# A change to a kernel

A Trainium2 kernel in raw Bass. Each change is traced through the code before it is run; then its result is given, and at the end why.

## The inputs

From the reference program:

~~~python
D_MODEL = 2048
BATCH = 1
SEQ = 256
DEPTH = 1
PLE_DIM = 256
EPS = 1e-6
N_HEADS_MLA = 16
Q_LORA = 512
KV_LORA = 512
QK_NOPE = 128
QK_ROPE = 64
V_DIM = 128
QK_DIM = QK_NOPE + QK_ROPE
ROPE_THETA = 10000.0
Q_BLOCK = 128
SSM_EXPAND = 2
D_INNER = SSM_EXPAND * D_MODEL
SSM_HEADDIM = 64
N_HEADS_SSM = D_INNER // SSM_HEADDIM
SSM_GROUPS = 8
HEADS_PER_GROUP = N_HEADS_SSM // SSM_GROUPS
D_STATE = 128
CONV_WIDTH = 4
CHUNK = 256
CONV_DIM = D_INNER + 2 * SSM_GROUPS * D_STATE
D_FF = ((8 * D_MODEL // 3 + 255) // 256) * 256
IN_SPLITS = (Q_LORA, KV_LORA, QK_ROPE, D_INNER, CONV_DIM, N_HEADS_SSM, D_MODEL, D_MODEL)
D_IN_PROJ = Q_LORA + KV_LORA + QK_ROPE + D_INNER + CONV_DIM + N_HEADS_SSM + 2 * D_MODEL
kernel_name = "hybrid_mla_ssd_gated_block"
~~~

The reference program's inputs, by name, type and shape:

~~~text
x: float32 [1, 256, 2048]
p: float32 [1, 1, 256, 256]
positions: int32 [1, 256]
mix_norm_pre: float32 [1, 2048]
mix_norm_post: float32 [1, 2048]
w_in: float32 [1, 2048, 15488]
q_norm: float32 [1, 512]
w_uq: float32 [1, 512, 3072]
kv_norm: float32 [1, 512]
w_ukv: float32 [1, 512, 4096]
conv_w: float32 [1, 4, 6144]
conv_b: float32 [1, 6144]
dt_bias: float32 [1, 64]
a_log: float32 [1, 64]
d_skip: float32 [1, 64]
ssm_norm: float32 [1, 4096]
w_attn_o: float32 [1, 2048, 2048]
w_ssm_o: float32 [1, 4096, 2048]
w_out: float32 [1, 2048, 2048]
ffn_norm_pre: float32 [1, 2048]
ffn_norm_post: float32 [1, 2048]
w_gate: float32 [1, 2048, 5632]
w_up: float32 [1, 2048, 5632]
w_down: float32 [1, 5632, 2048]
ple_norm_pre: float32 [1, 2048]
ple_norm_post: float32 [1, 2048]
w_ple_gate: float32 [1, 2048, 2048]
w_ple: float32 [1, 256, 2048]
~~~

## The kernel

This version passes the check below. Parts that the changes do not touch are left out, as marked.

~~~python
from contextlib import ExitStack
import numpy as np
import concourse.bass as bass
from concourse import mybir
F32 = mybir.dt.float32
F32R = mybir.dt.float32r
I32 = mybir.dt.int32
ALU = mybir.AluOpType
ACT = mybir.ActivationFunctionType
D_MODEL, SEQ, PLE_DIM, EPS = 2048, 256, 256, 1e-6
HEADS, Q_LORA, KV_LORA, NOPE, ROPE, VDIM = 16, 512, 512, 128, 64, 128
QK = NOPE + ROPE
SCALE = float(QK) ** -0.5
THETA = 10000.0
D_INNER, GROUPS, STATE, PDIM = 4096, 8, 128, 64
HEADS_SSM = D_INNER // PDIM
# ... lines 17 to 23 left out
C_X = C_Z + D_INNER
C_B = C_X + D_INNER
C_DT = C_X + CONV_DIM
C_GA = C_DT + HEADS_SSM
C_GS = C_GA + D_MODEL
P = 128
KT = D_MODEL // P
NEG = -1.0e30
# ... lines 32 to 38 stand in the diff
    "at": (4, 8),
    "ao": (8, 8),
    "wo": (8, 4),
# ... lines 42 to 60 left out
def build(nc, x, p_in, positions, mix_norm_pre, mix_norm_post, w_in, q_norm, w_uq, kv_norm, w_ukv,
# ... lines 62 to 64 left out
    V, S, T = nc.vector, nc.scalar, nc.tensor
# ... lines 66 to 74 left out
    END = H0 + 16384
# ... lines 76 to 86 left out
    cst = const("cst", [P, 384])
    ident, tri, ones, tri_ones = cst[:, 0:128], cst[:, 128:256], cst[:, 256:384], cst[:, 128:384]
# ... lines 89 to 97 left out
    kr, r_q, r_kv = keep[:, 0, :], keep[:, 1, :], keep[:, 2, :]
# ... lines 99 to 103 left out
    raw = at("raw", [P, RING, CHUNK], RAW0)
    whi = at("whi", [P, RING, CHUNK], HI0, F32R)
    wlo = at("wlo", [P, RING, CHUNK], LO0, F32R)
    u = at("u", [P, KT, 2, SEQ], U0, F32R)
    g = at("g", [P, 44, 2, SEQ], G0, F32R)
    m = at("m", [P, KT, SEQ], T0)
# ... lines 110 to 120 stand in the diff
    dsk = prep("dsk", [P, HEADS_SSM])
    d_xb, d_e, d_r, d_s, d_s2, d_q, da = (prep(n, [P, 2, HEADS_SSM])
                                          for n in ("d_xb", "d_e", "d_r", "d_s", "d_s2", "d_q", "da"))
    cumt = prep("cumt", [HEADS_SSM, SEQ])
    ssm = region(T0, END)
    acc_q = ssm("acc_q", [P, 2, SEQ])
    rs = ssm("rs", [P, 3, SEQ])
# ... lines 128 to 172 left out
    psum = nc.alloc_psum_tensor("acc", [P, 8, 512], F32)
    def bank(b):
        return psum[:, b, :]
# ... lines 176 to 180 left out
    def sem(name):
        if name not in names:
            names[name] = nc.alloc_semaphore(name)
        return names[name]
    raw_in = [sem(f"raw_in{i}") for i in range(RING)]
    w_in4 = w_in.rearrange("(q t p) n -> q p t n", t=4, p=P)
# ... lines 187 to 193 left out
    w_dn = w_down.rearrange("(t p) n -> p t n", p=P)
    w_pg4 = w_ple_gate.rearrange("(q t p) n -> q p t n", t=4, p=P)
# ... lines 196 to 206 stand in the diff
            if q == 0:
                return [w_in4[k][:, :, ds(it * STATE + first, STATE)] for first in (C_B, C_B + GROUPS * STATE)]
            first_col = {1: C_X, 2: C_X + 256, 3: C_Z, 4: C_Z + 256}[q]
            return [w_in4[k][:, :, ds(it * 512 + first_col, 256)]]
        if phase == "cq":
            q, k = divmod(c, 4)
            return [w_in4[k][:, :, 256 * q:256 * q + 256]]
        if phase == "so":
            if c < 4:
                return [w_in4[c][:, :, ds(it * 256 + C_GS, 256)]]
            return [w_so4[c - 4][:, :, ds(it * 256, 256)]]
        if phase == "at":
            if c < 2:
                return [w_uq2[c][:, :, ds(it * (2 * QK) + first, n)]
                        for first, n in ((0, NOPE), (QK, NOPE), (NOPE, ROPE), (QK + NOPE, ROPE))]
            return [w_ukv4[:, :, ds(it * 512 + 256 * hd + NOPE * (c - 2), NOPE)] for hd in range(2)]
        if phase == "ao":
            if c < 4:
                return [w_in4[c][:, :, ds(it * 256 + C_GA, 256)]]
            return [w_ao4[c - 4][:, :, ds(it * 256, 256)]]
        if phase == "wo":
            q, k = divmod(c, 4)
            return [w_wo4[k][:, :, ds(it * 512 + 256 * q, 256)]]
        if phase == "ff":
            return [(w_g4 if c < 4 else w_u4)[c % 4][:, :, ds(it * 256, 256)]]
        if phase == "dn":
            q, k = divmod(c, 12)
            return [w_dn[:, DN_AT[k]:DN_AT[k] + DN_KT[k], ds(it * 512 + 256 * q, 256)]]
        if phase == "pl":
            return [w_pl2[:, :, 512 * c:512 * c + 512]]
# ... lines 237 to 244 stand in the diff
        if phase == "dn":
            return DN_KT[c % 12] * 256
# ... lines 247 to 253 stand in the diff
        n = n + GROUPS
        if phase == "cq" or phase == "so":
            return n
        more = 3 if c % RING < 2 else 1
        return n + more * (it + 1) if phase == "at" else n + more * PHASES["at"][1]
    ctx = ExitStack()
    block = ctx.enter_context(nc.Block())
    @block.sync
# ... lines 262 to 271 stand in the diff
        sp.dma_start(rows[0:48, 1, :], conv_b.rearrange("(t p) -> t p", p=P)).then_inc(sem("rows_in"), 16)
        sp.dma_start(rows[48:80, 1, :], ssm_norm.rearrange("(t p) -> t p", p=P)).then_inc(sem("rows_in"), 16)
        for i in range(2):
            sp.dma_start(rows[0:96, 2 + i, :],
                         conv_w[2 * i:2 * i + 2, :].rearrange("a (t p) -> (a t) p", p=P)) \
                .then_inc(sem("rows_in"), 16)
# ... lines 278 to 287 stand in the diff
                o = 0
                for src in parts:
# ... lines 290 to 297 stand in the diff
                with sp.Fori(first, its) as it:
                    for c_ in range(per):
                        load(it, c_)
        out_view = out.rearrange("(b p) d -> p b d", p=P)
        for q in range(4):
            sp.wait_ge(sem("ot_ready"), 2 * q + 2)
            sp.dma_start(out_view[:, :, 512 * q:512 * q + 512],
                         ot[:, :, 512 * q:512 * q + 512]).then_inc(sem("out_done"), 16)
        sp.wait_ge(sem("out_done"), 64)
    @block.gpsimd
    def _(pool):
# ... lines 309 to 321 left out
        pool.wait_ge(sem("ssm_lo"), GROUPS + CREDIT["ssm_lo"])
# ... lines 323 to 331 left out
    def _(pe):
        for name, n in CREDIT.items():
            pe.sem_inc(sem(name), n)
        def mm3(o, wh, wl, xh, xl, start, stop):
            T.matmul(o, wh, xh, start=start, stop=False, skip_group_check=True)
            T.matmul(o, wh, xl, start=False, stop=False, skip_group_check=True)
            return T.matmul(o, wl, xh, start=False, stop=stop, skip_group_check=True)
        def begin(phase, it, c):
            pe.wait_ge(sem("lo_ready"), num(phase, it, c) + 1)
        def ring(c, n):
            slot = c % RING
            return (whi[:, slot, :].rearrange("p (t n) -> p t n", n=n),
                    wlo[:, slot, :].rearrange("p (t n) -> p t n", n=n))
        def chunk(phase, it, c, banks, src, kts, start, stop, cols=256):
            begin(phase, it, c)
            wh, wl = ring(c, cols)
            for i, b in enumerate(banks):
                for j, kt in enumerate(kts):
                    if phase in ("ff", "dn"):
                        T.matmul(bank(b), wh[:, j, i * P:i * P + P], src[:, kt, :, :].rearrange("p a s -> p (a s)"),
                                 start=start and j == 0, stop=False, skip_group_check=True)
                        last = T.matmul(bank(b)[:, 0:SEQ], wl[:, j, i * P:i * P + P], src[:, kt, 0, :],
                                        start=False, stop=stop and j == len(kts) - 1, skip_group_check=True)
                        continue
                    last = mm3(bank(b)[:, 0:SEQ], wh[:, j, i * P:i * P + P], wl[:, j, i * P:i * P + P],
                               src[:, kt, 0, :], src[:, kt, 1, :],
                               start and j == 0, stop and j == len(kts) - 1)
            last.then_inc(sem("chunk_done"), 1)
        def group(phase, it, c0, banks, src, k0=0, n=4, after=None):
            for i in range(n):
# ... lines 362 to 367 stand in the diff
        for i, n in enumerate((V_KEEP, 80, 96, 96)):
# ... lines 369 to 388 stand in the diff
                last = mm3(bank(0)[:, 0:SEQ], wh[:, j, :], wl[:, j, :], u[:, kt, 0, :], u[:, kt, 1, :],
                           kt == 0, kt == KT - 1)
            last.then_inc(sem("chunk_done"), 1)
# ... lines 392 to 398 stand in the diff
            T.matmul(bank(6)[:, 0:64], tri, da[:, 0, :], start=True, stop=True)
            T.matmul(bank(6)[:, 64:128], ones, da[:, 0, :], start=True, stop=False)
            T.matmul(bank(6)[:, 64:128], tri, da[:, 1, :], start=False, stop=True).then_inc(sem("cum_mm"), 1)
            T.matmul(bank(7)[0:64, 0:SEQ], da[:, 0, :], tri_ones, start=True, stop=False)
            T.matmul(bank(7)[0:64, P:SEQ], da[:, 1, :], tri, start=False, stop=True).then_inc(sem("cum_mm"), 1)
        def ssd_step(it, c_):
# ... lines 405 to 409 left out
            if c_ in (0, 3):
                blk = c_ // 3
                if blk:
                    pe.wait_ge(sem("cbm_ev"), it)
                for t in range(4):
                    last = T.transpose(bank(7 - blk)[:, t * P:t * P + P], xs[:, t, blk * P:blk * P + P], ident)
                last.then_inc(sem("xtr_mm"), 1)
            if c_ in (5, 7, 9, 11):
# ... lines 418 to 425 left out
                T.matmul(bank(b)[:, 0:256], xdt[:, 0, p, 0:128], ea[:, 0:256], start=True, stop=False,
                         skip_group_check=True)
                T.matmul(bank(b)[:, 128:256], xdt[:, 1, p, 0:128], ea[:, 256:384], start=False, stop=False,
                         skip_group_check=True)
                T.matmul(bank(b)[:, 128:256], xdt[:, 1, p, 64:192], eb[:, 256:384], start=False, stop=False,
                         skip_group_check=True)
                T.matmul(bank(b)[:, 0:256], xdt[:, 0, p, 64:192], eb[:, 0:256], start=False, stop=True,
                             skip_group_check=True).then_inc(sem("y_mm"), 1)
            if c_ == 14:
                pe.wait_ge(sem("sq_ready"), it)
                for t in range(4):
                    last = T.matmul(bank(7)[:, 0:256], ones, sq[:, t, :], start=t == 0, stop=t == 3)
                last.then_inc(sem("ss_mm"), 1)
        def ssm_group(it):
            head = isinstance(it, int)
            for c_ in range(20):
                q, k = divmod(c_, 4)
                banks = ((4, 5), (0, 1), (2, 3), (0, 1), (2, 3))[q]
                if k == 0:
                    if q == 0 and not head:
# ... lines 446 to 462 stand in the diff
        ssm_group(0)
        with pe.Fori(1, GROUPS) as it:
            ssm_group(it)
        for c_ in range(16):
            q, k = divmod(c_, 4)
            banks = ((4, 5), (0, 1), (2, 3), (4, 5))[q]
            if k == 0 and q == 0:
                pe.wait_ge(sem("conv_done"), GROUPS * 6 - 4)
            if k == 0 and q in (1, 2):
                pe.wait_ge(sem("z_act"), GROUPS)
# ... lines 473 to 476 left out
        def so_iter(it, after=None):
# ... lines 478 to 480 left out
            if isinstance(it, int):
                pe.wait_ge(sem("ssm_lo"), GROUPS + CREDIT["ssm_lo"])
            group("so", it, 4, (2, 3), g, n=8)
        def norms_qkv(i):
            if i == 3:
                pe.wait_ge(sem("accq"), ACCQ[4])
                for k in range(2):
                    pe.wait_ge(sem("ms"), GROUPS)
# ... lines 489 to 495 left out
        T.matmul(bank(4)[:, SEQ:2 * SEQ], dupk, kr[0:64, :], start=True, stop=True).then_inc(sem("krot_mm"), 1)
        pe.wait_ge(sem("rkv_ready"), 1)
        for blk in range(2):
            last = T.transpose(bank(5)[:, blk * P:blk * P + P], r_kv[:, blk * P:blk * P + P], ident)
        last.then_inc(sem("rkvt_mm"), 1)
        with pe.Fori(1, 8) as it:
            so_iter(it)
        def attn_rot(it):
# ... lines 504 to 508 left out
            T.matmul(bank(6)[:, 0:SEQ], rotm, qp[:, :], start=True, stop=True).then_inc(sem("rot_mm"), 1)
        def attn_scores(it):
# ... lines 511 to 516 left out
            for hd in range(2):
                for q, o, n in ((0, 0, 128), (1, 128, 256)):
                    t = slice(q * P, q * P + P)
                    T.matmul(bank(4 + hd)[:, o:o + n], qn[:, hd, t], kn[:, hd, 0:n], start=True, stop=False)
                    last = T.matmul(bank(4 + hd)[:, o:o + n], qr[:, hd, t], kpe[:, 0:n], start=False, stop=True)
                last.then_inc(sem("scores_mm"), 1)
        def attn_turn(it):
            for hd in range(2):
# ... lines 525 to 530 left out
                for j in range(3):
                    last = T.transpose(bank(6 + hd)[:, j * P:j * P + P], sc[:, hd, j * P:j * P + P], ident)
                last.then_inc(sem("pt_mm"), 1)
        def attn_values(it):
# ... lines 535 to 541 left out
            last.then_inc(sem("av_mm"), 1)
# ... lines 543 to 594 left out
        for c_ in range(4):
# ... lines 596 to 599 left out
        def ao_iter(it, after=None):
# ... lines 601 to 624 left out
        def two_groups(phase, it, src, k0, free, after=None, gate=None):
# ... lines 626 to 634 left out
        def in_turns(phase, step):
            for c_ in range(8):
                k, q = divmod(c_, 2)
                if q == 0:
                    for j in (2 * k, 2 * k + 1):
# ... lines 640 to 644 left out
                        last.then_inc(sem("hss_mm"), 1)
                    pe.wait_ge(sem("u_lo"), KT * (step + 1) + 4 * k + 4)
# ... lines 647 to 649 left out
        def x_again(c_):
            if c_ in (0, 1, 4, 5):
# ... lines 652 to 655 left out
                for b in (4 + 2 * (i % 2), 5 + 2 * (i % 2)):
# ... lines 657 to 659 left out
                    for k in range(2):
                        for blk in range(2):
                            last = T.transpose(bank(b)[:, k * SEQ + blk * P:k * SEQ + blk * P + P],
                                               x_tok2[:, blk, (kt + k) * P:(kt + k) * P + P], ident)
                    last.then_inc(sem("ht_mm"), 1)
# ... lines 665 to 667 left out
        def ss_total(phase, acc, sq_t, b):
# ... lines 669 to 672 left out
            for k in range(2):
                last = T.matmul(bank(b)[:, 0:SEQ], ones, sq_t[:, k, :], start=False, stop=k == 1,
                                skip_group_check=True)
            last.then_inc(sem("tot_mm"), 1)
# ... lines 677 to 689 left out
        def dn_iter(it):
            for c_ in range(24):
# ... lines 692 to 696 left out
                if isinstance(it, int) and c_ == 12:
                    pe.wait_ge(sem("p_in"), 16)
                    for i in range(2):
                        for blk in range(2):
                            last = T.transpose(bank(4)[:, i * SEQ + blk * P:i * SEQ + blk * P + P],
                                               p_tok[:, blk, i * P:i * P + P], ident)
                    last.then_inc(sem("pt8_mm"), 1)
# ... lines 704 to 712 left out
        for c_ in range(4):
# ... lines 714 to 727 left out
        for j in range(8):
# ... lines 729 to 731 left out
            for blk in range(2):
                for k in range(2):
                    last = T.transpose(bank(j)[:, blk * SEQ + k * P:blk * SEQ + k * P + P],
                                       h[:, 2 * j + k, blk * P:blk * P + P], ident)
# ... lines 736 to 745 stand in the diff
            act.wait_ge(sem("chunk_done"), num(phase, it, c_last) + 1)
        def rstd(src, tmp, name, n):
            act.wait_ge(sem(name + "_ms"), n)
# ... lines 749 to 761 stand in the diff
            for k in range(2):
# ... lines 763 to 772 stand in the diff
                                 scale=gp_main[:, 18 + t:19 + t], bias=gp_main[:, 24 + t:25 + t]) \
                                     .then_inc(sem("conv_acc"), 1)
# ... lines 775 to 781 stand in the diff
                conv_first(it, (4, 5), (4, 5))
            if c_ in (10, 14):
                i = (c_ - 10) // 4
                group_end("ssm", it, 7 + 4 * i)
                if not head:
                    act.wait_ge(sem("y_skip"), it * 4 + (2 * i - 2))
                conv_first(it, (2 * i, 2 * i + 1), (2 * i, 2 * i + 1))
            if c_ == 19:
                act.wait_ge(sem("conv_done"), it * 6 + 6)
                S.activation(xs[:, :, :], xs[:, :, :], ACT.Silu).then_inc(sem("xs_act"), 1)
        def ssm_side(it, c_):
            if c_ == 2:
                group_end("ssm", it - 1, 19)
                act.wait_ge(sem("ssm_lo"), it - 1 + CREDIT["ssm_lo"])
                S.activation(z[:, :, :], psum[:, 0:4, 0:SEQ], ACT.Silu).then_inc(sem("z_act"), 1)
            if c_ in (5, 6, 9, 11):
                p = (5, 6, 9, 11).index(c_)
# ... lines 799 to 801 left out
            if c_ == 14:
                act.wait_ge(sem("yz"), it * 4)
                S.activation(sq[:, :, :], z[:, :, :], ACT.Square).then_inc(sem("sq_ready"), 1)
            if c_ == 18:
# ... lines 806 to 808 left out
                S.activation(rs[:, 1, :], rs[:, 1, :], ACT.Exp, scale=-0.5).then_inc(sem("r0"), 1)
                act.wait_ge(sem("yn"), it * 4)
# ... lines 811 to 824 stand in the diff
        with act.Fori(1, GROUPS) as it:
            for c_ in range(20):
                split("ssm", it, c_)
                ssm_side(it, c_)
                ssm_main(it, c_)
        def split_c(q):
# ... lines 831 to 839 left out
            S.activation(sqc, psum[:, b:b + 2, 0:SEQ], ACT.Square).then_inc(sem("c_sq"), 1)
        for c_ in range(20):
# ... lines 842 to 849 left out
        for c_ in range(4, 12):
            split("so", 0, c_)
            if c_ == 5:
# ... lines 853 to 855 left out
                for k, r in ((0, r_q), (1, r_kv)):
                    act.wait_ge(sem("qkv_ln"), k + 1)
                    S.activation(r, r, ACT.Exp, scale=-0.5).then_inc(sem("qkv_r0"), 1)
            if c_ == 6:
                act.wait_ge(sem("ssm_lo"), GROUPS + CREDIT["ssm_lo"])
# ... lines 861 to 870 left out
        def attn_side(it, c_):
            later = not (isinstance(it, int) and it == 1)
            if c_ == 0 and later:
                for hd in range(2):
# ... lines 875 to 877 left out
                    S.activation(pt[:, hd, :], bank(6 + hd)[:, 0:384], ACT.Copy).then_inc(sem("pt_ev"), 1)
            if c_ == 1 and later:
                act.wait_ge(sem("av_mm"), it - 1)
                S.activation(g[:, bass.ds(it * 2 - 4, 2), 0, :], bank(7).rearrange("p (a s) -> p a s", a=2),
                             ACT.Copy).then_inc(sem("o_hi"), 1)
            if c_ == 3 and not (isinstance(it, int) and it > 8):
                for hd in range(2):
                    for q, o, n in ((0, 0, 128), (1, 128, 256)):
                        act.wait_ge(sem("smax"), it * 2 - 1 + hd)
                        S.activation(sc[:, hd, o:o + n], sc[:, hd, o:o + n], ACT.Exp,
                                     bias=nm[:, hd, q:q + 1], scale=SCALE,
                                     accum_out=ls[:, hd, q:q + 1]).then_inc(sem("pexp"), 1)
        for c_ in range(4):
            split("at", 0, c_)
        for c_ in range(4):
# ... lines 893 to 902 left out
        def ao_hi(it):
            act.wait_ge(sem("mixed"), it)
            S.activation(g[:, bass.ds(it * 2 + 14, 2), 0, :], prod[:, :, :], ACT.Copy).then_inc(sem("ao_hi"), 1)
        for c_ in range(8):
# ... lines 907 to 934 left out
        def h_copy(n):
            act.wait_ge(sem("ht_mm"), n + 1)
            b = (4, 5, 6, 7)[n % 4]
            S.activation(h[:, 2 * n:2 * n + 2, :], bank(b)[:, :], ACT.Copy).then_inc(sem("h_ev"), 1)
        for c_ in range(8):
# ... lines 940 to 947 left out
        for c_ in range(4):
# ... lines 949 to 973 left out
        def gate_half(it, c_last, b):
            group_end("ff", it, c_last)
            S.activation(gx[:, :, :], psum[:, b:b + 2, SEQ:2 * SEQ], ACT.Copy).then_inc(sem("gx_cp"), 1)
# ... lines 977 to 979 left out
        def ff_side(it, c_):
            if c_ == 2:
                group_end("ff", it - 1, 7)
                S.activation(ux[:, :, :], psum[:, 2:4, SEQ:2 * SEQ], ACT.Copy).then_inc(sem("ux_cp"), 1)
            if c_ == 3:
                act.wait_ge(sem("ff_prod"), it)
                S.activation(g[:, bass.ds(it * 2 - 2, 2), 0, :], fu[:, :, :], ACT.Copy).then_inc(sem("ff_hi"), 1)
# ... lines 987 to 990 left out
        for c_ in range(8):
# ... lines 992 to 1002 left out
        def dn_half(k, last_chunk, b):
            group_end("dn", *last_chunk)
            S.activation(dx[:, :, :], psum[:, b:b + 2, SEQ:2 * SEQ], ACT.Copy).then_inc(sem("dx_cp"), 1)
        def dn_square(k, tile):
            act.wait_ge(sem("dn_acc"), k + CREDIT["dn_acc"])
            act.wait_ge(sem("dn_cp"), k + 1 + CREDIT["dn_cp"])
            S.activation(sq_d[:, :, :], m[:, bass.ds(tile, 2), :], ACT.Square).then_inc(sem("dn_sq"), 1)
# ... lines 1010 to 1019 left out
        for c_ in range(24):
# ... lines 1021 to 1032 left out
        for c_ in range(4):
# ... lines 1034 to 1037 left out
        def ee_out(n):
            act.wait_ge(sem("chunk_done"), BASE["pl"] + n + 1)
            S.activation(ee[:, 4 * n:4 * n + 4, :], psum[:, 4:8, 0:SEQ], ACT.Copy).then_inc(sem("ee_ev"), 1)
# ... lines 1041 to 1050 left out
        def pg_side(k, last_chunk, b, c_, tile):
# ... lines 1052 to 1054 left out
            else:
                act.wait_ge(sem("pg_e"), k + 1)
                act.wait_ge(sem("pg_acc"), k + CREDIT["pg_acc"])
                S.activation(sq_n[:, 0, :, :], ee[:, bass.ds(tile, 2), :], ACT.Square).then_inc(sem("pg_sq"), 1)
# ... lines 1059 to 1063 left out
        for c_ in range(8):
# ... lines 1065 to 1076 left out
        rstd(keep[:, 0, :], keep[:, 1, :], "tot", 3)
        for j in range(8):
            act.wait_ge(sem("ot_mm"), j + 1)
            S.activation(ot[:, :, 2 * j * P:2 * j * P + 2 * P],
                             bank(j)[:, :].rearrange("p (b n) -> p b n", b=2), ACT.Copy) \
                                 .then_inc(sem("ot_ready"), 1)
# ... lines 1083 to 1089 stand in the diff
        def group_end(phase, it, c_last):
            dve.wait_ge(sem("chunk_done"), num(phase, it, c_last) + 1)
        def both(r):
            return r.unsqueeze(1).to_broadcast([P, 2, SEQ])
        steps = [0]
        def link(ins):
            steps[0] += 1
            ins.then_inc(sem("dve_step"), 1)
            dve.wait_ge(sem("dve_step"), steps[0])
        def newton(ms, r0, tmp, final, dst=None):
            link(V.tensor_tensor(tmp, r0, r0, ALU.mult))
            link(V.scalar_tensor_tensor(tmp, tmp, -0.5, ms, ALU.mult, ALU.mult))
            ins = V.scalar_tensor_tensor(tmp if dst is None else dst, tmp, 1.5, r0, ALU.add, ALU.mult)
            if final:
# ... lines 1104 to 1116 stand in the diff
        V.tensor_copy(pv[:, :], pv_all[:, 0:V_KEEP]).then_inc(sem("pv_kept"), 1)
        for b in range(8):
            dve.wait_ge(sem("u_hi"), 2 * b + 2)
            for k in range(2):
                kt = 2 * b + k
                V.scalar_tensor_tensor(u[:, kt, 1, :], bank(b)[:, k * SEQ:k * SEQ + SEQ],
# ... lines 1123 to 1130 stand in the diff
        V.tensor_copy(gp_taps[:, :, :, 0:4], taps[:, :, 0:32].rearrange("p a (g t) -> p a g t", t=4))
        for i in range(2):
            V.tensor_copy(gp_taps[:, :, :, 4 + i], taps[:, :, 32 + 8 * i:40 + 8 * i])
# ... lines 1134 to 1138 left out
        for i in range(2):
            half = slice(64 * i, 64 * i + 64)
            last = V.tensor_copy(gp_all[half, :, 34:38],
                                 dsk[half, :].rearrange("p (g t i) -> p g t i", t=4, i=2)[:, :, :, i])
            if i == 0:
                link(last)
        last.then_inc(sem("gp_all"), 1)
        dve.wait_ge(sem("gp_all"), 1)
# ... lines 1147 to 1153 stand in the diff
            link(V.tensor_scalar(d_r[:, :, :], d_e[:, :, :], 2.0, None, ALU.add))
            link(V.reciprocal(d_r[:, :, :], d_r[:, :, :]))
            link(V.tensor_tensor(d_s[:, :, :], d_e[:, :, :], d_r[:, :, :], ALU.mult))
            link(V.tensor_tensor(d_s2[:, :, :], d_s[:, :, :], d_s[:, :, :], ALU.mult))
            link(V.tensor_scalar(d_q[:, :, :], d_s2[:, :, :], 2.0 / 15, None, ALU.mult))
# ... lines 1159 to 1166 left out
        def conv_rest(it, pair, tiles, banks):
            for k, a in enumerate((2, 1, 0)):
                for i, (t, b) in enumerate(zip(tiles, banks)):
                    if k == 0:
                        dve.wait_ge(sem("conv_acc"), it * 6 + (2 * pair + i + 1))
                    else:
                        dve.wait_ge(sem("conv_tap"), it * 12 + (4 * pair + 2 * (k - 1) + i + 1))
                    sh = 3 - a
                    ins = V.scalar_tensor_tensor(xs[:, t, sh:SEQ], bank(b)[:, 0:SEQ - sh],
                                                 gp_main[:, 6 * a + t:6 * a + t + 1], xs[:, t, sh:SEQ],
                                                 ALU.mult, ALU.add)
                    ins.then_inc(sem("conv_done" if k == 2 else "conv_tap"), 1)
        def ssm_main(it, c_):
            if c_ == 0:
                if not isinstance(it, int):
                    dve.wait_ge(sem("conv_acc"), it * 6)
                V.tensor_copy(gp_main[:, :], gp_all[:, bass.ds(it, 1), 0:30].rearrange("p a n -> p (a n)")) \
                    .then_inc(sem("gpm"), 1)
                dve.wait_ge(sem("gpm"), it + 1)
            if c_ == 7:
                conv_rest(it, 0, (4, 5), (4, 5))
            if c_ == 11:
                conv_rest(it, 1, (0, 1), (0, 1))
            if c_ == 15:
                conv_rest(it, 2, (2, 3), (2, 3))
        def decays(it, p):
            for hd in (2 * p, 2 * p + 1):
                if hd >= 4:
                    dve.wait_ge(sem("y_mm"), it * 4 - 4 + (hd - 4) // 2 + 1)
                for blk, o, n in ((0, 0, 256), (1, 256, 128)):
                    V.tensor_scalar(e[:, hd % 4, o:o + n], cumb[:, hd, SEQ - n:SEQ], cum_g[:, blk, hd:hd + 1],
# ... lines 1198 to 1202 left out
        def x_dt(it, blk):
            dve.wait_ge(sem("xtr_mm"), it * 2 - 1 + blk)
# ... lines 1205 to 1208 left out
        def y_gate(it, p):
# ... lines 1210 to 1212 left out
            V.scalar_tensor_tensor(yb[:, p % 2, :], xs[:, p, :], gp_side[:, 4 + p:5 + p],
                                       bank(7 - p % 2)[:, 0:SEQ], ALU.mult, ALU.add).then_inc(sem("y_skip"), 1)
            dve.wait_ge(sem("y_skip"), it * 4 - 3 + p)
            V.tensor_tensor(z[:, p, :], z[:, p, :], yb[:, p % 2, :], ALU.mult).then_inc(sem("yz"), 1)
        def ssm_side(it, c_):
# ... lines 1218 to 1272 left out
            if c_ == 19:
                dve.wait_ge(sem("ssm_hi"), it)
                tiles = bass.ds(it * 4 - 4, 4)
                V.tensor_tensor(g[:, tiles, 1, :], z[:, :, :], g[:, tiles, 0, :].bitcast(F32), ALU.subtract) \
# ... lines 1277 to 1288 stand in the diff
                dve.wait_ge(sem("cumt_ev"), 1)
        with dve.Fori(1, GROUPS) as it:
            for c_ in range(20):
                split("ssm", it, c_)
                ssm_side(it, c_)
                ssm_main(it, c_)
        def split_c(q):
# ... lines 1296 to 1304 left out
            if q % 2 == 0:
                V.tensor_tensor(acc, sqc[:, 0, :], sqc[:, 1, :], ALU.add).then_inc(sem("accq"), 1)
            else:
                V.tensor_tensor(acc, acc, sqc[:, 0, :], ALU.add).then_inc(sem("accq"), 1)
                dve.wait_ge(sem("accq"), ACCQ[q] + 1)
                V.tensor_tensor(acc, acc, sqc[:, 1, :], ALU.add).then_inc(sem("accq"), 1)
        for c_ in range(20):
# ... lines 1312 to 1334 left out
        for c_ in range(4, 12):
# ... lines 1336 to 1431 left out
        for c_ in range(4):
# ... lines 1433 to 1446 left out
        for c_ in range(4):
# ... lines 1448 to 1469 left out
        for c_ in range(8):
# ... lines 1471 to 1490 left out
        for c_ in range(8):
# ... lines 1492 to 1504 left out
        for c_ in range(4):
# ... lines 1506 to 1512 left out
        def residual(step, src, w_post, w_next, extra=None):
# ... lines 1514 to 1530 left out
                        .then_inc(sem("u_lo"), 1)
# ... lines 1532 to 1572 left out
        for c_ in range(8):
# ... lines 1574 to 1596 left out
        for c_ in range(24):
# ... lines 1598 to 1611 left out
        for c_ in range(4):
# ... lines 1613 to 1641 left out
        for c_ in range(8):
# ... lines 1643 to 1657 left out
        for c_ in (0, 2, 3):
# ... lines 1659 to 1697 left out
~~~

## The check

Each version is built for the chip and then run in the instruction-level simulator with its race detector on. The run must end, and the outputs must be finite and agree with the reference within bounds. A version can fail by a data race, a semaphore race, a deadlock, NaN or inf, wrong values, a read of memory that it has not written, or a refusal by the build. The simulator fills memory that was never written with NaN and refuses most reads of bytes that still belong to an earlier tile.

## Change 1, to the kernel above

~~~diff
--- before.py
+++ after.py
@@ -32,7 +32,7 @@
 RING = 4
 CHUNK = 1024
 PHASES = {
-    "kr": (4, 1),
+    "bc": (4, 1),
     "ssm": (20, 8),
     "cq": (16, 1),
     "so": (12, 8),
@@ -110,11 +110,11 @@
     h = at("h", [P, KT, SEQ], H0)
     first = region(G0, G0 + 32 * 2048)
     x_tok = first("x_tok", [P, 2, D_MODEL])
-    xn_tok = first("xn_tok", [P, 2, D_MODEL])
     sq_tok = first("sq_tok", [P, D_MODEL])
+    dg = first("dg", [P, 2, P])
     rows = first("rows", [P, 4, P])
     pv_all = first("pv_all", [P, V_ALL])
-    st0 = first("st0", [P, 8])
+    st0 = first("st0", [P, 2, 8])
     prep = region(G0 + 32 * 2048, G0 + 36 * 2048)
     dtb = prep("dtb", [P, HEADS_SSM])
     alog = prep("alog", [P, HEADS_SSM])
@@ -196,11 +196,15 @@
     w_pl2 = w_ple.rearrange("(t p) n -> p t n", p=P)
     D_IN = w_in.shape[1]
     TURNS = ("ff", "pg")
+    def rope_dt(phase, it, c):
+        return phase == "ssm" and isinstance(it, int) and it == 0 and c < 4
     def source(phase, it, c):
         ds = bass.ds
         if phase in TURNS and isinstance(it, int):
             c = c % 2 * 4 + c // 2
-        if phase == "kr":
+        if phase == "bc":
+            return [w_in4[c][:, :, first:first + STATE] for first in (C_B, C_B + GROUPS * STATE)]
+        if rope_dt(phase, it, c):
             return [w_in4[c][:, :, first:first + 64] for first in (C_KR, C_DT)]
         if phase == "ssm":
             q, k = divmod(c, 4)
@@ -237,8 +241,8 @@
         q, k = divmod(c, 4)
         return [w_pg4[k][:, :, ds(it * 512 + 256 * q, 256)]]
     FIRST_COLUMN = {"so": (4,), "at": (0, 2), "ao": (4,), "wo": (0,), "ff": (0, 4), "dn": (0,), "pg": (0,)}
-    def width(phase, c):
-        if phase == "kr":
+    def width(phase, it, c):
+        if rope_dt(phase, it, c):
             return 4 * P
         if phase == "at" and c < 2:
             return 2 * 2 * QK
@@ -247,7 +251,7 @@
         return CHUNK
     def loads(phase, it, c):
         n = it * (PHASES[phase][0] // RING) + (BASE[phase] // RING + c // RING + 2)
-        if phase == "kr":
+        if phase == "bc":
             return n
         if phase == "ssm":
             return n + (it + 1)
@@ -262,10 +266,13 @@
     def _(sp):
         x_view = x.rearrange("(b p) d -> b p d", p=P)
         for b in range(2):
-            sp.dma_start(x_tok[:, b, :], x_view[b]).then_inc(sem(f"x_in{b}"), 16)
-        sp.dma_start(cst[:, :], cst_in).then_inc(sem("cst_in"), 16)
-        vec = [(mix_norm_pre, 16, 0), (mix_norm_post, 16, 16), (ffn_norm_pre, 16, 32), (ffn_norm_post, 16, 48),
-               (ple_norm_pre, 16, 64), (ple_norm_post, 16, 80), (q_norm, 4, 96), (kv_norm, 4, 100)]
+            for i in range(2):
+                cols = slice(1024 * i, 1024 * i + 1024)
+                sp.dma_start(x_tok[:, b, cols], x_view[b][:, cols]).then_inc(sem(f"x_in{b}{i}"), 16)
+        for src, o in zip(source("bc", 0, 0), (0, STATE)):
+            sp.dma_start(raw[:, 0, :].rearrange("p (t n) -> p t n", t=4)[:, :, o:o + STATE], src) \
+                .then_inc(raw_in[0], 16)
+        vec = [(ffn_norm_pre, 16, 32), (ffn_norm_post, 16, 48), (ple_norm_pre, 16, 64), (ple_norm_post, 16, 80)]
         for v, n, at_row in vec:
             sp.dma_start(rows[at_row:at_row + n, 0, :], v.rearrange("(t p) -> t p", p=P)) \
                 .then_inc(sem("rows_in"), 16)
@@ -278,10 +285,10 @@
         for phase, (per, its) in PHASES.items():
             def load(it, c):
                 slot = c % RING
-                w = width(phase, c)
+                w = width(phase, it, c)
                 parts = source(phase, it, c)
                 dst = raw[:, slot, 0:w].rearrange("p (t n) -> p t n", t=parts[0].shape[1])
-                if phase != "kr":
+                if phase != "bc":
                     sp.wait_ge(sem("lo_ready"), num(phase, it, c) - RING + 1)
                     if c in FIRST_COLUMN.get(phase, ()):
                         sp.sem_inc(sem("slot_free"), 1)
@@ -290,8 +297,8 @@
                     sp.dma_start(dst[:, :, o:o + src.shape[2]], src).then_inc(raw_in[slot], 16)
                     o += src.shape[2]
             first = 0
-            if its == 1 or phase in TURNS:
-                for c_ in range(per):
+            if its == 1 or phase in TURNS or phase == "ssm":
+                for c_ in range(1 if phase == "bc" else 0, per):
                     load(0, c_)
                 first = 1
             if its > 1:
@@ -362,6 +369,17 @@
                 chunk(phase, it, c0 + i, banks, src, range(k0 + 4 * i, k0 + 4 * i + 4), i == 0, i == n - 1)
                 if after:
                     after(i)
+        def x_transposed(b, blk):
+            for k in range(2):
+                kt = 2 * b + k
+                last = T.matmul(bank(b)[:, k * SEQ + blk * P:k * SEQ + blk * P + P],
+                                x_tok[:, blk, kt * P:kt * P + P], dg[:, blk, :], start=True, stop=True,
+                                skip_group_check=True)
+            if blk:
+                last.then_inc(sem("xt_mm"), 1)
+        pe.wait_ge(sem("dg_ready"), 1)
+        for b in range(7):
+            x_transposed(b, 0)
         pe.wait_ge(sem("cst_in"), 16)
         pe.wait_ge(sem("rows_in"), 12 * 16)
         at_col = 0
@@ -369,20 +387,17 @@
             last = T.transpose(bank(7)[:, at_col:at_col + n], rows[0:n, i, :], cst[0:n, 0:n])
             at_col += n
         last.then_inc(sem("pv_mm"), 1)
-        for b in range(8):
-            if b == 0:
-                pe.wait_ge(sem("xn_ready"), 2)
-            if b == 7:
-                pe.wait_ge(sem("pv_ev"), 1)
-            for k in range(2):
-                for blk in range(2):
-                    kt = 2 * b + k
-                    last = T.transpose(bank(b)[:, k * SEQ + blk * P:k * SEQ + blk * P + P],
-                                       xn_tok[:, blk, kt * P:kt * P + P], ident)
-            last.then_inc(sem("xt_mm"), 1)
+        pe.wait_ge(sem("dg_ready"), 2)
+        for b in range(7):
+            x_transposed(b, 1)
+        pe.wait_ge(sem("pv_ev"), 1)
+        x_transposed(7, 0)
+        x_transposed(7, 1)
         for c_ in range(4):
-            begin("kr", 0, c_)
-            pe.wait_ge(sem("u_lo"), max(6, 4 * c_ + 4))
+            pe.wait_ge(sem("u_lo"), max(11, 4 * c_ + 4))
+            chunk("bc", 0, c_, (4, 5), u, range(4 * c_, 4 * c_ + 4), c_ == 0, c_ == 3)
+        def rope_dt_chunk(c_):
+            begin("ssm", 0, c_)
             wh, wl = ring(c_, 128)
             for j in range(4):
                 kt = 4 * c_ + j
@@ -392,7 +407,7 @@
         def dt_by_tokens():
             pe.wait_ge(sem("kr_ev"), 1)
             for blk in range(2):
-                last = T.transpose(bank(1 + blk)[:, 0:64], kr[64:P, blk * P:blk * P + P], cst[64:P, 64:P])
+                last = T.transpose(bank(6 + blk)[:, 0:64], kr[64:P, blk * P:blk * P + P], cst[64:P, 64:P])
             last.then_inc(sem("dt_mm"), 1)
         def cum_sums():
             pe.wait_ge(sem("da_ready"), 1)
@@ -446,17 +461,19 @@
                         pe.wait_ge(sem("conv_done"), it * 6 - 4)
                     if q == 1 and head:
                         pe.wait_ge(sem("kr_ev"), 1)
-                        pe.wait_ge(sem("dt_xb"), 2)
                     if q in (1, 2) and not head:
                         pe.wait_ge(sem("z_act"), it)
                     if q == 3:
                         pe.wait_ge(sem("conv_done"), it * 6 + 4)
                     if q == 4:
                         pe.wait_ge(sem("conv_done"), it * 6 + 6)
+                if head and q == 0:
+                    rope_dt_chunk(c_)
+                    continue
                 chunk("ssm", it, c_, banks, u, range(4 * k, 4 * k + 4), k == 0, k == 3)
-                if head and c_ == 0:
+                if head and c_ == 5:
                     dt_by_tokens()
-                if head and c_ == 11:
+                if head and c_ == 13:
                     cum_sums()
                 if not head:
                     ssd_step(it, c_)
@@ -736,10 +753,15 @@
             last.then_inc(sem("ot_mm"), 1)
     @block.scalar
     def _(act):
+        S.preload_act_table_set("natural_log_exp_and_others")
+        act.dma_start(cst[:, :], cst_in).then_inc(sem("cst_in"), 16)
+        for v, n, at_row in ((mix_norm_pre, 16, 0), (mix_norm_post, 16, 16), (q_norm, 4, 96), (kv_norm, 4, 100)):
+            act.dma_start(rows[at_row:at_row + n, 0, :], v.rearrange("(t p) -> t p", p=P)) \
+                .then_inc(sem("rows_in"), 16)
         def split(phase, it, c):
-            slot, w = c % RING, width(phase, c)
+            slot, w = c % RING, width(phase, it, c)
             act.wait_ge(raw_in[slot], loads(phase, it, c) * 16)
-            if phase != "kr":
+            if phase != "bc":
                 act.wait_ge(sem("chunk_done"), num(phase, it, c) - RING + 1)
             S.activation(whi[:, slot, 0:w], raw[:, slot, 0:w], ACT.Copy).then_inc(sem("hi_ready"), 1)
         def group_end(phase, it, c_last):
@@ -749,13 +771,16 @@
             S.activation(tmp, src, ACT.Ln).then_inc(sem(name + "_ln"), 1)
             act.wait_ge(sem(name + "_ln"), n)
             S.activation(tmp, tmp, ACT.Exp, scale=-0.5).then_inc(sem(name + "_r0"), 1)
-        for b in range(2):
-            act.wait_ge(sem(f"x_in{b}"), 16)
-            S.activation(sq_tok[:, :], x_tok[:, b, :], ACT.Square, accum_out=st0[:, b:b + 1]) \
+        def x_square(b):
+            act.wait_ge(sem(f"x_in{b}0"), 16)
+            if b:
+                act.wait_ge(sem("x_ssq"), 1)
+            S.activation(sq_tok[:, 0:1024], x_tok[:, b, 0:1024], ACT.Square, accum_out=st0[:, b, 0:1]) \
                 .then_inc(sem("x_ssq"), 1)
-            if b == 0:
-                act.wait_ge(sem("x_ssq"), 1)
-        rstd(st0[:, 2:4], st0[:, 4:6], "x", 1)
+        x_square(0)
+        rstd(st0[:, 0, 2:3], st0[:, 0, 3:4], "x", 1)
+        x_square(1)
+        rstd(st0[:, 1, 2:3], st0[:, 1, 3:4], "x", 2)
         act.wait_ge(sem("pv_ev"), 1)
         for b in range(8):
             act.wait_ge(sem("xt_mm"), b + 1)
@@ -763,10 +788,8 @@
                 kt = 2 * b + k
                 S.activation(u[:, kt, 0, :], bank(b)[:, k * SEQ:k * SEQ + SEQ], ACT.Identity,
                                  scale=pv_all[:, V_MIXPRE + kt:V_MIXPRE + kt + 1]).then_inc(sem("u_hi"), 1)
-            if b in (1, 3, 5, 6):
-                split("kr", 0, (1, 3, 5, 6).index(b))
-        group_end("kr", 0, 3)
-        S.activation(kr, bank(0)[:, 0:SEQ], ACT.Copy).then_inc(sem("kr_ev"), 1)
+            if b in (0, 2, 4, 6):
+                split("bc", 0, b // 2)
         def conv_first(it, tiles, banks):
             for t, b in zip(tiles, banks):
                 S.activation(xs[:, t, :], bank(b)[:, 0:SEQ], ACT.Identity,
@@ -775,7 +798,7 @@
         def ssm_main(it, c_):
             head = isinstance(it, int)
             if c_ == 6:
-                group_end("ssm", it, 3)
+                group_end(*(("bc", 0, 3) if head else ("ssm", it, 3)))
                 act.wait_ge(sem("gpm"), it + 1)
                 if not head:
                     act.wait_ge(sem("cb_mm"), it)
@@ -811,14 +834,17 @@
                 S.activation(g[:, bass.ds(it * 4 - 4, 4), 0, :], z[:, :, :], ACT.Copy).then_inc(sem("ssm_hi"), 1)
         for c_ in range(20):
             split("ssm", 0, c_)
-            if c_ == 2:
+            if c_ == 7:
+                group_end("ssm", 0, 3)
+                S.activation(kr, bank(0)[:, 0:SEQ], ACT.Copy).then_inc(sem("kr_ev"), 1)
+            if c_ == 10:
                 act.wait_ge(sem("dt_xb"), 2)
                 S.activation(d_e[:, :, :], d_xb[:, :, :], ACT.Abs).then_inc(sem("dt_abs"), 1)
                 act.wait_ge(sem("heads_in"), 48)
                 S.activation(alog[:, :], alog[:, :], ACT.Exp).then_inc(sem("a_exp"), 1)
                 act.wait_ge(sem("dt_abs"), 1)
                 S.activation(d_e[:, :, :], d_e[:, :, :], ACT.Exp, scale=-1.0).then_inc(sem("dt_exp"), 1)
-            if c_ == 15:
+            if c_ == 17:
                 act.wait_ge(sem("cum_mm"), 2)
                 S.activation(cumt[:, :], bank(7)[0:64, 0:SEQ], ACT.Copy).then_inc(sem("cumt_ev"), 1)
             ssm_main(0, c_)
@@ -1083,7 +1109,7 @@
     @block.vector
     def _(dve):
         def split(phase, it, c):
-            slot, w = c % RING, width(phase, c)
+            slot, w = c % RING, width(phase, it, c)
             dve.wait_ge(sem("hi_ready"), num(phase, it, c) + 1)
             V.tensor_tensor(wlo[:, slot, 0:w], raw[:, slot, 0:w], whi[:, slot, 0:w].bitcast(F32), ALU.subtract) \
                 .then_inc(sem("lo_ready"), 1)
@@ -1104,13 +1130,19 @@
                 ins.then_inc(sem(final), 1)
             else:
                 link(ins)
-        dve.wait_ge(sem("x_ssq"), 2)
-        V.tensor_scalar(st0[:, 2:4], st0[:, 0:2], 1.0 / D_MODEL, EPS, ALU.mult, ALU.add).then_inc(sem("x_ms"), 1)
-        dve.wait_ge(sem("x_r0"), 1)
-        newton(st0[:, 2:4], st0[:, 4:6], st0[:, 6:8], None)
         for b in range(2):
-            V.tensor_scalar(xn_tok[:, b, :], x_tok[:, b, :], st0[:, 6 + b:7 + b], None, ALU.mult) \
-                .then_inc(sem("xn_ready"), 1)
+            dve.wait_ge(sem(f"x_in{b}1"), 16)
+            link(V.tensor_tensor_reduce(out=sq_tok[:, 1024:2048], in0=x_tok[:, b, 1024:2048],
+                                        in1=x_tok[:, b, 1024:2048], scale=1.0, scalar=EPS * D_MODEL,
+                                        op0=ALU.mult, op1=ALU.add, accum_out=st0[:, b, 1:2]))
+            dve.wait_ge(sem("x_ssq"), b + 1)
+            V.tensor_scalar(st0[:, b, 2:3], st0[:, b, 0:1], st0[:, b, 1:2], 1.0 / D_MODEL, ALU.add, ALU.mult) \
+                .then_inc(sem("x_ms"), 1)
+            dve.wait_ge(sem("x_r0"), b + 1)
+            newton(st0[:, b, 2:3], st0[:, b, 3:4], st0[:, b, 4:5], None)
+            if b == 0:
+                dve.wait_ge(sem("cst_in"), 16)
+            V.tensor_scalar(dg[:, b, :], ident, st0[:, b, 4:5], None, ALU.mult).then_inc(sem("dg_ready"), 1)
         dve.wait_ge(sem("pv_mm"), 1)
         V.tensor_copy(pv_all[:, :], bank(7)[:, 0:V_ALL]).then_inc(sem("pv_ev"), 1)
         dve.wait_ge(sem("pv_ev"), 1)
@@ -1123,8 +1155,8 @@
                                            pv_all[:, V_MIXPRE + kt:V_MIXPRE + kt + 1],
                                            u[:, kt, 0, :].bitcast(F32), ALU.mult, ALU.subtract) \
                                                .then_inc(sem("u_lo"), 1)
-            if b in (2, 4, 6, 7):
-                split("kr", 0, (2, 4, 6, 7).index(b))
+            if b in (0, 2, 4, 6):
+                split("bc", 0, b // 2)
         link(V.memset(xdt[:, :, :, 64:128], 0.0))
         taps = pv_all[:, V_TAP:V_ALL].rearrange("p (a n) -> p a n", a=4)
         gp_taps = gp_all[:, :, 0:24].rearrange("p g (a t) -> p a g t", t=6)
@@ -1147,7 +1179,7 @@
         def prepare_dt():
             dve.wait_ge(sem("dt_mm"), 1)
             for blk in range(2):
-                V.tensor_tensor(d_xb[:, blk, :], bank(1 + blk)[:, 0:64], dtb[:, :], ALU.add) \
+                V.tensor_tensor(d_xb[:, blk, :], bank(6 + blk)[:, 0:64], dtb[:, :], ALU.add) \
                     .then_inc(sem("dt_xb"), 1)
         def softplus():
             dve.wait_ge(sem("dt_exp"), 1)
@@ -1277,12 +1309,12 @@
                     .then_inc(sem("ssm_lo"), 1)
         for c_ in range(20):
             split("ssm", 0, c_)
-            if c_ == 1:
+            if c_ == 9:
                 prepare_dt()
-            if c_ == 4:
+            if c_ == 12:
                 softplus()
             ssm_main(0, c_)
-            if c_ == 15:
+            if c_ == 17:
                 dve.wait_ge(sem("cum_mm"), 1)
                 V.tensor_copy(cum_tok[:, :, :].rearrange("p b h -> p (b h)"), bank(6)[:, 0:128]) \
                     .then_inc(sem("cum_ev"), 1)
~~~

### Trace

1. The hunks, in order.
- `PHASES`: "kr" becomes "bc", still (4, 1).
- `first` region: `xn_tok` goes, `dg` [P,2,P] comes, `st0` becomes [P,2,8].
- `source`: new `rope_dt`; "bc" loads the B and C columns; ssm trip 0, chunks 0..3 load rope and dt columns.
- `width` takes `it`; `loads` renames the phase.
- Sync: four x DMAs on `x_in{b}{i}`; bc chunk 0 loaded early on `raw_in[0]`; `cst` and four row DMAs leave.
- Sync loop: ssm trip 0 unrolled; bc starts at chunk 1.
- PE: `x_transposed` matmuls into banks 0..7; bc chunks into banks 4, 5; `rope_dt_chunk` into bank 0.
- `dt_by_tokens` moves to banks 6, 7; the `dt_xb` wait goes; steps move to c_ 5 and 13.
- ACT: table preload, `cst` and row DMAs, `x_square`, two `rstd` calls, `kr` copy at c_ 7, dt at 10, `cumt` at 17.
- DVE: `tensor_tensor_reduce`, `dg`, `prepare_dt` at 9, `softplus` at 12, `cum_tok` at 17.

2. Do the `raw_in` counts still match `loads`? Old kr chunks had two parts, bc chunks have two. With BASE["bc"] = 0, `n = 0 + 0 + 0 + 2 = 2`, so ACT waits for 32; slot 0 gets its two parts from the early loop, slots 1..3 from `range(1, per)`. Ssm trip 0, c < 4: BASE 4, `n = 1 + 0 + 2 = 3`, plus 1 gives 4; the rope and dt parts are two more. Chunk 4: n = 5, one part. Trip 1, chunk 0: 5 + 3 + 2 = 10 = 2 + 2 + 4 + 2. Inside `Fori(1, 8)` `it` is a register and `rope_dt` is false. The early destination `raw[:, 0, :]` as t=4 gives 256 columns, two pieces of 128. `rows_in`: 4 + 2 + 2 on sync and 4 on ACT make 12, and PE waits `12 * 16`.

3. The norm. ACT writes `sq_tok[:, 0:1024]` and `st0[:, b, 0]`; DVE writes `sq_tok[:, 1024:2048]` and `st0[:, b, 1]`. The rewrites for b = 1 stand behind `x_ssq >= 1` on ACT and `link` on DVE. Mean square is (s0 + s1 + EPS·D)/D, provided `scalar` seeds the sum once; the Trainium skill does not say what `tensor_tensor_reduce` does with `scalar`. `rstd(..., "x", 2)` waits `x_ms >= 2`, `x_ln >= 2`; each has one increment per b. `dg` reads `ident` after `cst_in >= 16` and `st0[:, b, 4]` after the last `link` in `newton`. PE reads `x_tok` after `dg_ready`, which follows `x_in{b}1` directly and `x_in{b}0` through `x_ssq`.

4. Several `start=True` matmuls in one bank: does one spoil another? The Trainium skill, "PSUM — Partial Sum Buffer", states that the first-matmul flag clears bits and not data. Each of the four writes is a whole group on its own 128 columns, so the data stays. The product is x[tok, d]·rstd[tok], both operands fp32 in SBUF. `xt_mm` rises at blk 1 only, in bank order 0..7; bank 7 is written after `pv_ev >= 1`.

5. The bc chunks write banks 4, 5. Readers are the `u_hi` and `u_lo` ops for kt 8..11. The wait is `max(11, 4*c_+4)` = 11, 11, 12, 16. Chunk 0 runs `for i, b in enumerate(banks)`, so it writes bank 4 and then bank 5, `bank(5)[:, 0:SEQ]`. `u_lo >= 11` covers kt 0..10. The op for kt = 11 is b = 5, k = 1 and reads `bank(5)[:, 256:512]`. Is it ordered before the write?
- The other wait is `begin("bc", 0, 0)`: `lo_ready >= 1`, raised by DVE's `split("bc", 0, 0)` after b = 0, long before kt 11.
- Nothing else on PE stands between the wait and the matmuls.
- ACT's read for kt 11 is closed: DVE's b = 5 ops wait `u_hi >= 12` before raising `u_lo` to 11.
- DVE's own read for kt 11 raises `u_lo` to 12, and PE first waits for 12 at c_ = 2.
So PE's write to bank 5 is unordered with DVE's read of bank 5. The bytes differ: columns 0..255 against 256..511. The same PSUM page states that two engines on one bank and quadrant collide whether or not the columns are disjoint.

6. Compare the constant of the passing code: `max(6, 4*c_+4)` before a write to bank 0, where 2 would cover that bank's readers. Six covers kt 0..5, the whole of banks 0..2, which were the banks kr and `dt_by_tokens` wrote. The like count for banks 4, 5 is 2·5 + 2 = 12; the change has 11. In time, PE issues twelve matmuls on bank 4 before touching bank 5, while DVE has one 256-column op left, so the overlap is unlikely on the chip; but no semaphore gives the order.

7. Bank 0 in ssm trip 0. `rope_dt_chunk` follows bc chunk 3, which waited `u_lo >= 16`. ACT copies `kr` at c_ 7 after `group_end("ssm", 0, 3)`; PE's chunk 4 rewrites bank 0 after `kr_ev >= 1`. Is there a cycle? ACT's `split("ssm", 0, 7)` needs `chunk_done >= 11 - 4 + 1 = 8`, which is ssm chunk 3, before PE's wait. The `kr` copy precedes split 8, which needs chunk 4. At c_ 6 `conv_first` waits for bc chunk 3. No wait looks forward.

8. Banks 6, 7. `dt_by_tokens` writes them after chunk 5; their last readers are kt 12..15. At c_ = 3 the wait is 16: `4*3 + 4 = 16`. `u_lo` counts one per kt, and kt runs to 15, so 16 covers all. DVE's `prepare_dt` at c_ 9 follows split 9 (ACT needs `chunk_done >= 10`, chunk 5) and waits `dt_mm`. Both of its reads precede `dt_xb >= 2`, then `dt_exp`, `softplus` at 12, `da_ready`, and `cum_sums` after chunk 13, so the rewrite of banks 6, 7 is ordered. The removed `dt_xb` wait guarded banks 1, 2 only. At c_ 17 split needs chunk 13 (`21 - 3 = 18`), and `cum_mm` follows it on PE with DVE past c_ 12. The increment of `da_ready` lies in lines left out.

9. New forms. DMAs from the ACT queue are plain fp32 copies, allowed by the Trainium skill, "DMA: Bandwidth & Descriptors". The definitions of `preload_act_table_set` and `tensor_tensor_reduce` are not printed. Space shrinks: 16 KiB of `xn_tok` go, 1 KiB of `dg` comes.

10. Weighing. Counts, deadlock and values close in steps 2 to 4, 7 and 8. One access stays open: PE's write of `bank(5)[:, 0:256]` in bc chunk 0 against DVE's read of `bank(5)[:, 256:512]` for kt 11, under `u_lo >= 11`. The missing order is there on every schedule, though a real overlap is narrow, and a detector that goes by bytes alone would let it by. The forecast is a PSUM bank conflict at the first bc chunk.

Verdict before the run: it fails with a data race (chance of passing: 35 in 100).

### Result

The version failed with a data race.

~~~text
PsumBankConflict: PSUM bank conflict (core 0): PE WRITE(acc) and the earlier DVE READ(acc) both use PSUM bank 5, partitions 0-31, and nothing orders them: the earlier instruction is DVE instruction #31 and engine PE is only synchronized with DVE instructions through #30.
Prior Instruction I-8759 : DVE TensorScalarPtr out=[dt.float32r@u_64_set+5888:[[8192, 128], [1, 256]]] in=[dt.float32@acc_set+2816:[[4096, 128], [1, 256]], dt.float32@pv_all_72_set+11:[[376, 128], [1, 1]], dt.float32@u_64_set+5632:[[8192, 128], [1, 256]]] op0=AluOpType.mult reverse0=False op1=AluOpType.subtract reverse1=False apply_transpose=False is_tensor_scalar_addr=False is_scalar_tensor_tensor=True is_tensor_tensor_scan=False negate_second_output=False  update:S[u_lo]++1
Current Instruction I-1255 :  PE Matmult out=[dt.float32@acc_set+2560:[[4096, 128], [1, 256]]] in=[dt.float32r@u_64_set:[[8192, 128], [1, 256]], dt.float32r@whi_62_set+128:[[4096, 128], [1, 128]]] start_tensor_calc=True stop_tensor_calc=False tile_size=(128, 128) tile_position=(0, 0) 
~~~

## Why change 1 failed

Another version passed the same check. Against the failing version (the hunks that bear on the fault; 5 others are left out):

~~~diff
--- before.py
+++ after.py
@@ -394,20 +394,20 @@
         x_transposed(7, 0)
         x_transposed(7, 1)
         for c_ in range(4):
-            pe.wait_ge(sem("u_lo"), max(11, 4 * c_ + 4))
-            chunk("bc", 0, c_, (4, 5), u, range(4 * c_, 4 * c_ + 4), c_ == 0, c_ == 3)
+            pe.wait_ge(sem("u_lo"), 4 * c_ + 4)
+            chunk("bc", 0, c_, (0, 1), u, range(4 * c_, 4 * c_ + 4), c_ == 0, c_ == 3)
         def rope_dt_chunk(c_):
             begin("ssm", 0, c_)
             wh, wl = ring(c_, 128)
             for j in range(4):
                 kt = 4 * c_ + j
-                last = mm3(bank(0)[:, 0:SEQ], wh[:, j, :], wl[:, j, :], u[:, kt, 0, :], u[:, kt, 1, :],
+                last = mm3(bank(6)[:, 0:SEQ], wh[:, j, :], wl[:, j, :], u[:, kt, 0, :], u[:, kt, 1, :],
                            kt == 0, kt == KT - 1)
             last.then_inc(sem("chunk_done"), 1)
         def dt_by_tokens():
             pe.wait_ge(sem("kr_ev"), 1)
             for blk in range(2):
-                last = T.transpose(bank(6 + blk)[:, 0:64], kr[64:P, blk * P:blk * P + P], cst[64:P, 64:P])
+                last = T.transpose(bank(7)[:, 64 * blk:64 * blk + 64], kr[64:P, blk * P:blk * P + P], cst[64:P, 64:P])
             last.then_inc(sem("dt_mm"), 1)
         def cum_sums():
             pe.wait_ge(sem("da_ready"), 1)
~~~

After `pe.wait_ge(sem("u_lo"), max(11, 4 * c_ + 4))`, bc chunk 0 writes banks `(4, 5)`. `u_lo` rises once per kt, so 11 covers kt 0..10. The DVE op for kt 11 (b = 5, k = 1) raises it to 12.

That op is I-8759: it reads `acc_set+2816` = 5·512 + 256, bank 5 from column 256, with scalar `pv_all_72_set+11`. I-1255 writes `acc_set+2560` = 5·512, columns 0..255, with weights `whi_62_set+128`: the chunk's first matmul on bank 5. PE is ordered through DVE #30; the read is #31.

The rule comes from the Trainium skill, "PSUM — Partial Sum Buffer": two engines on one bank and quadrant collide even on disjoint columns. The message agrees with it.

The kernel before the change wrote only bank 0 here, behind `max(6, ...)`, where 2 covers that bank's readers. The repair sends the chunks to `(0, 1)` behind `4 * c_ + 4`: 4 covers kt 0..3, all DVE reads of both banks, and ACT's through `u_hi >= 4`. This cures the fault.

On a chip an overlap would raise status 1004 and could corrupt the read. Twelve matmuls on bank 4 come first, so an overlap is likely rare; not run.

The trace in hindsight. Step 5 decided it: it named the pair that the message reports, kt 11 against bc chunk 0 on bank 5. Step 6 gave the needed count, 12.

Steps 2, 7 and 8 took `BASE` and `num` from left-out lines; step 8 also the increment of `da_ready`. Step 6 guessed why the old constant was 6.

The message settles the doubt of step 10: for two engines in PSUM the detector goes by bank and partitions, not bytes. The failing version ran past `preload_act_table_set` and `tensor_tensor_reduce` to DVE #31, so the build accepts them; the printed hunks do not show whether the passing version keeps them, so step 9 is answered for the build only. Whether `scalar` seeds the sum once, the doubt of step 3, stays open. The trace named no second fault.

To carry over. When a matmul group moves to other PSUM banks behind a counting semaphore, list every reader of each bank it writes, on any columns, and check that the wait value includes the last reader's increment.
